# Semaphore wait clean-up: waits for zero dropped, an initial credit on the alibi semaphore, and per-pair first-unit waits on PE removed

A Trainium2 kernel in raw Bass, reviewed for correctness before it was run.

## The reference

~~~python
import jax, jax.numpy as jnp
from jax import lax
import numpy as np
D_MODEL = 2048
BATCH = 1
SEQ = 256
DEPTH = 2
N_A_LAYERS = DEPTH // 2
N_B_LAYERS = DEPTH - N_A_LAYERS
MLA_HEADS = 16
Q_LORA = 512
KV_LORA = 512
QK_NOPE = 128
QK_ROPE = 64
QK_HEAD = QK_NOPE + QK_ROPE
V_HEAD = 128
MLA_WIDTH = MLA_HEADS * V_HEAD
A_IN_COLS = Q_LORA + KV_LORA + QK_ROPE + MLA_WIDTH
ROPE_THETA = 10000.0
Q_BLOCK = 128
DIL_GROUPS = ((128, 1), (512, 4), (2048, 16))
N_GROUPS = 3
DIL_HEADS = 16
DIL_HEAD_DIM = 128
DIL_WIDTH = DIL_HEADS * DIL_HEAD_DIM
B_Q_COLS = N_GROUPS * DIL_WIDTH
B_IN_COLS = B_Q_COLS + DIL_WIDTH
KV_SHARED_COLS = 2 * N_GROUPS * DIL_WIDTH
LOOKBACK = 128
BAND_BLK = 128
ALIBI_MAX = 8.0
EPS = 1e-6
NEG_INF = -1e30
kernel_name = "yoco_mla_dilated_alibi_hybrid"
def rms_norm(x, g):
    xf = x.astype(jnp.float32)
    y = xf * lax.rsqrt(jnp.mean(xf * xf, axis=-1, keepdims=True) + EPS)
    return y.astype(x.dtype) * g
def rope(x, pos):
    half = QK_ROPE // 2
    inv = ROPE_THETA ** (-jnp.arange(half, dtype=jnp.float32) / half)
    ang = pos.astype(jnp.float32)[:, None] * inv[None, :]
    cos = jnp.cos(ang)[None, :, None, :]
    sin = jnp.sin(ang)[None, :, None, :]
    x1 = x[..., :half].astype(jnp.float32)
    x2 = x[..., half:].astype(jnp.float32)
    out = jnp.concatenate([x1 * cos - x2 * sin, x2 * cos + x1 * sin], axis=-1)
    return out.astype(x.dtype)
def causal_dense_attention(q, k, v):
    B, S, H, E = q.shape
    nb = S // Q_BLOCK
    scale = E ** -0.5
    kpos = jnp.arange(S)
    def one_block(i):
        start = i * Q_BLOCK
        qb = lax.dynamic_slice_in_dim(q, start, Q_BLOCK, axis=1)
        s = jnp.einsum('bqhe,bkhe->bhqk', qb, k, preferred_element_type=jnp.float32) * scale
        qpos = start + jnp.arange(Q_BLOCK)
        s = jnp.where(kpos[None, :] <= qpos[:, None], s, NEG_INF)
        p = jax.nn.softmax(s, axis=-1)
        return jnp.einsum('bhqk,bkhd->bqhd', p.astype(v.dtype), v)
    o = lax.map(one_block, jnp.arange(nb))
    return jnp.moveaxis(o, 0, 1).reshape(B, S, H, v.shape[-1]).astype(q.dtype)
def dilated_group_attention(q, k, v, dilation, slopes):
    B, S, H, E = q.shape
    L = S // dilation
    nb = -(-L // BAND_BLK)
    Lp = nb * BAND_BLK
    def strided(a, front):
        a = a.reshape(B, L, dilation, H, E).transpose(0, 2, 1, 3, 4)
        return jnp.pad(a, ((0, 0), (0, 0), (front, Lp - L), (0, 0), (0, 0)))
    qs = strided(q, 0).reshape(B, dilation, nb, BAND_BLK, H, E)
    kp = strided(k, BAND_BLK)
    vp = strided(v, BAND_BLK)
    def band(a):
        prev = a[:, :, :Lp].reshape(B, dilation, nb, BAND_BLK, H, E)
        cur = a[:, :, BAND_BLK:].reshape(B, dilation, nb, BAND_BLK, H, E)
        return jnp.concatenate([prev, cur], axis=3)
    kb, vb = band(kp), band(vp)
    s = jnp.einsum('brnqhe,brnkhe->brnhqk', qs, kb, preferred_element_type=jnp.float32)
    rel = jnp.arange(BAND_BLK)[:, None] + BAND_BLK - jnp.arange(2 * BAND_BLK)[None, :]
    key_n = (jnp.arange(nb)[:, None] - 1) * BAND_BLK + jnp.arange(2 * BAND_BLK)[None, :]
    valid = ((rel >= 0) & (rel <= LOOKBACK))[None] & (key_n >= 0)[:, None, :]
    alibi = -slopes[:, None, None] * (dilation * rel).astype(jnp.float32)[None]
    s = jnp.where(valid[None, None, :, None], s * (E ** -0.5) + alibi[None, None, None], NEG_INF)
    m = jnp.max(s, axis=-1, keepdims=True)
    p = jnp.exp(s - m)
    den = jnp.sum(p, axis=-1)
    o = jnp.einsum('brnhqk,brnkhe->brnqhe', p.astype(v.dtype), vb, preferred_element_type=jnp.float32)
    o = o / jnp.moveaxis(den, 3, 4)[..., None]
    lse = jnp.moveaxis(m[..., 0] + jnp.log(den), 3, 4)
    def unstrided(a):
        a = a.reshape((B, dilation, Lp) + a.shape[4:])[:, :, :L]
        return jnp.swapaxes(a, 1, 2).reshape((B, S) + a.shape[3:])
    return unstrided(o), unstrided(lse)
def mla_layer(h, ln, w_in, ln_q, w_q_up, ln_kv, w_kv_up, g_q, g_k, w_o):
    B, S, _ = h.shape
    u = rms_norm(h, ln) @ w_in
    c_q = u[..., :Q_LORA]
    c_kv = u[..., Q_LORA:Q_LORA + KV_LORA]
    k_pe = u[..., Q_LORA + KV_LORA:Q_LORA + KV_LORA + QK_ROPE]
    gate = u[..., Q_LORA + KV_LORA + QK_ROPE:]
    q = (rms_norm(c_q, ln_q) @ w_q_up).reshape(B, S, MLA_HEADS, QK_HEAD)
    kv = (rms_norm(c_kv, ln_kv) @ w_kv_up).reshape(B, S, MLA_HEADS, QK_NOPE + V_HEAD)
    v = kv[..., QK_NOPE:]
    k = jnp.concatenate([kv[..., :QK_NOPE],
                         jnp.broadcast_to(k_pe[:, :, None, :], (B, S, MLA_HEADS, QK_ROPE))], axis=-1)
    q = rms_norm(q, g_q)
    k = rms_norm(k, g_k)
    pos = jnp.arange(S)
    q = jnp.concatenate([q[..., :QK_NOPE], rope(q[..., QK_NOPE:], pos)], axis=-1)
    k = jnp.concatenate([k[..., :QK_NOPE], rope(k[..., QK_NOPE:], pos)], axis=-1)
    o = causal_dense_attention(q, k, v).reshape(B, S, MLA_WIDTH)
    return h + (o * jax.nn.silu(gate)) @ w_o
def shared_kv(h, ln, w_kv, g_k):
    B, S, _ = h.shape
    u = (rms_norm(h, ln) @ w_kv).reshape(B, S, 2, N_GROUPS, DIL_HEADS, DIL_HEAD_DIM)
    k = rms_norm(u[:, :, 0], g_k[:, None, :])
    v = u[:, :, 1]
    return k, v
def dilated_layer(h, k_sh, v_sh, ln, w_in, g_q, w_o):
    B, S, _ = h.shape
    u = rms_norm(h, ln) @ w_in
    q_all = u[..., :B_Q_COLS].reshape(B, S, N_GROUPS, DIL_HEADS, DIL_HEAD_DIM)
    gate = u[..., B_Q_COLS:]
    slopes = 2.0 ** (-ALIBI_MAX * jnp.arange(1, DIL_HEADS + 1, dtype=jnp.float32) / DIL_HEADS)
    outs, lses = [], []
    for g, (_, dil) in enumerate(DIL_GROUPS):
        q = rms_norm(q_all[:, :, g], g_q[g])
        o_g, lse_g = dilated_group_attention(q, k_sh[:, :, g], v_sh[:, :, g], dil, slopes)
        outs.append(o_g)
        lses.append(lse_g)
    wts = jax.nn.softmax(jnp.stack(lses, axis=-1), axis=-1)
    o = jnp.einsum('bshge,bshg->bshe', jnp.stack(outs, axis=3), wts)
    o = o.astype(h.dtype).reshape(B, S, DIL_WIDTH)
    return h + (o * jax.nn.silu(gate)) @ w_o
def setup_inputs(seed: int = 0) -> dict:
    key = jax.random.key(seed)
    ks = jax.random.split(key, 20)
    f32 = jnp.float32
    def w(k, shape, fan_in):
        return jax.random.normal(k, shape, f32) * (fan_in ** -0.5)
    def gain(k, shape):
        return 1.0 + 0.02 * jax.random.normal(k, shape, f32)
    nA, nB = N_A_LAYERS, N_B_LAYERS
    return {
        "x": jax.random.normal(ks[0], (BATCH, SEQ, D_MODEL), f32),
        "a_ln": gain(ks[1], (nA, D_MODEL)),
        "a_w_in": w(ks[2], (nA, D_MODEL, A_IN_COLS), D_MODEL),
        "a_ln_q": gain(ks[3], (nA, Q_LORA)),
        "a_w_q_up": w(ks[4], (nA, Q_LORA, MLA_HEADS * QK_HEAD), Q_LORA),
        "a_ln_kv": gain(ks[5], (nA, KV_LORA)),
        "a_w_kv_up": w(ks[6], (nA, KV_LORA, MLA_HEADS * (QK_NOPE + V_HEAD)), KV_LORA),
        "a_q_norm": gain(ks[7], (nA, QK_HEAD)),
        "a_k_norm": gain(ks[8], (nA, QK_HEAD)),
        "a_w_o": w(ks[9], (nA, MLA_WIDTH, D_MODEL), MLA_WIDTH),
        "kv_ln": gain(ks[10], (D_MODEL,)),
        "kv_w": w(ks[11], (D_MODEL, KV_SHARED_COLS), D_MODEL),
        "kv_k_norm": gain(ks[12], (N_GROUPS, DIL_HEAD_DIM)),
        "b_ln": gain(ks[13], (nB, D_MODEL)),
        "b_w_in": w(ks[14], (nB, D_MODEL, B_IN_COLS), D_MODEL),
        "b_q_norm": gain(ks[15], (nB, N_GROUPS, DIL_HEAD_DIM)),
        "b_w_o": w(ks[16], (nB, DIL_WIDTH, D_MODEL), DIL_WIDTH),
    }
def reference(x, a_ln, a_w_in, a_ln_q, a_w_q_up, a_ln_kv, a_w_kv_up, a_q_norm, a_k_norm, a_w_o,
              kv_ln, kv_w, kv_k_norm, b_ln, b_w_in, b_q_norm, b_w_o):
    h = x
    k_sh, v_sh = None, None
    for layer in range(DEPTH):
        if layer < N_A_LAYERS:
            i = layer
            h = mla_layer(h, a_ln[i], a_w_in[i], a_ln_q[i], a_w_q_up[i], a_ln_kv[i], a_w_kv_up[i],
                          a_q_norm[i], a_k_norm[i], a_w_o[i])
        else:
            if layer == N_A_LAYERS:
                k_sh, v_sh = shared_kv(h, kv_ln, kv_w, kv_k_norm)
            j = layer - N_A_LAYERS
            h = dilated_layer(h, k_sh, v_sh, b_ln[j], b_w_in[j], b_q_norm[j], b_w_o[j])
    return h
_drawn_inputs = setup_inputs
def setup_inputs(seed=0):
    import zlib
    import numpy as np
    out = dict(_drawn_inputs(seed))
    spreads = {}
    factors = {'a_ln': 8.0,
     'a_ln_q': 8.0,
     'a_ln_kv': 8.0,
     'a_q_norm': 8.0,
     'a_k_norm': 8.0,
     'kv_ln': 8.0,
     'kv_k_norm': 8.0,
     'b_ln': 8.0,
     'b_q_norm': 8.0}
    for name, (base, spread) in spreads.items():
        noise = np.random.default_rng([zlib.crc32(name.encode()), seed]).standard_normal(out[name].shape)
        drawn = base * np.exp(spread * noise) if base else spread * noise
        out[name] = __import__('jax').numpy.asarray(drawn.astype(out[name].dtype))
    for name, factor in factors.items():
        out[name] = (out[name] * factor).astype(out[name].dtype)
    return out
~~~

## The kernel before

This version passed the check below.

Parts that the change does not touch are left out, as marked.

~~~python
from contextlib import ExitStack
import numpy as np
import concourse.bass as bass
from concourse import mybir
F32 = mybir.dt.float32
ALU = mybir.AluOpType
ACT = mybir.ActivationFunctionType
AX_X = mybir.AxisListType.X
P = 128
SEQ = 256
D = 2048
KC = D // P
TILES = SEQ // P
HEADS = 16
PAIRS = HEADS // 2
LORA = 512
LC = LORA // P
ROPE = 64
HALF = ROPE // 2
QK = P + ROPE
GROUPS = 3
EPS = 1e-6
NEG = -1e30
RING = 4
SLOT = 4 * 512
MLA_STEPS = 4
B_STEPS = 20
OUT_STEPS = 16
IN_STEPS = 2 * 4 + 1
# ... lines 30 to 37 left out
OUT_FILLS = 4
B_FILLS = [(0, 4, 512), (4, 4, 512), (8, 4, 512), (12, 4, 512), (16, 2, 256), (18, 2, 256)]
# ... lines 40 to 42 left out
UNITS = 4
# ... lines 44 to 52 left out
GAIN_COLS = {}
# ... lines 54 to 58 left out
N_GAINS = _at
CONST_COLS = {}
# ... lines 61 to 65 left out
N_CONSTS = _at
def build_program(nc, xT, consts, gains, w_in, w_pe, w_kv, w_gate, w_q, w_out_a, w_b, w_out_b, outT):
    ctx = ExitStack()
    with ctx:
        def sb(name, shape):
            return ctx.enter_context(nc.sbuf_tensor(name, shape, F32))
        def sem(name):
            return ctx.enter_context(nc.semaphore(name))
# ... lines 74 to 115 left out
        acc = ctx.enter_context(nc.psum_tensor("acc", [P, 2, TILES, 512], F32))
        score = ctx.enter_context(nc.psum_tensor("score", [P, 512], F32))
        turn = ctx.enter_context(nc.psum_tensor("turn", [P, 512], F32))
        pv_bank = ctx.enter_context(nc.psum_tensor("pv_bank", [P, 512], F32))
        og_bank = ctx.enter_context(nc.psum_tensor("og_bank", [P, 512], F32))
# ... lines 121 to 133 left out
        sin = cst("sin").rearrange("p (t d) -> p t d", t=TILES)
        loaded = sem("loaded")
        slot_full = [sem(f"slot_full{s}") for s in range(RING)]
        slot_used = sem("slot_used")
# ... lines 138 to 146 left out
        squares = sem("squares")
        sums = sem("sums")
        means = sem("means")
        pool_step = sem("pool_step")
        rms_ready = sem("rms_ready")
        rows_ready = sem("rows_ready")
        turn_full = sem("turn_full")
        turn_read = sem("turn_read")
        rot_step = sem("rot_step")
        pe_ready = sem("pe_ready")
# ... lines 157 to 162 left out
        gate_exp = sem("gate_exp")
        gate_step = sem("gate_step")
        gate_done = sem("gate_done")
        scored = sem("scored")
        mask_done = sem("mask_done")
        top_ready = sem("top_ready")
        prob_ready = sem("prob_ready")
        den_ready = sem("den_ready")
        pv_ready = sem("pv_ready")
        og_ready = sem("og_ready")
        og_turned = sem("og_turned")
        o_ready = sem("o_ready")
        mask_begun = sem("mask_begun")
        store_begun = sem("store_begun")
        alibi_ready = sem("alibi_ready")
        stored = sem("stored")
        block = ctx.enter_context(nc.Block())
        @block.sync
        def _(sp):
            sp.dma_start(res[:, 0:KC // 2], xT[:, 0:KC // 2]).then_inc(loaded, 16)
            sp.dma_start(gain[:], gains).then_inc(loaded, 16)
            sp.dma_start(res[:, KC // 2:KC], xT[:, KC // 2:KC]).then_inc(loaded, 16)
            def load(n, static_n, src, width):
                s = static_n % RING
                if static_n >= RING:
                    sp.wait_ge(slot_used, n - (RING - 1))
                sp.dma_start(ring[:, s, 0:width], src).then_inc(slot_full[s], 16)
            for n in range(8):
                load(n, n, w_in[n], SLOT)
                if n == 0:
                    sp.dma_start(con[:], consts).then_inc(loaded, 16)
            load(8, 8, w_pe, KC * ROPE)
            with sp.Fori(0, PAIRS) as i:
                n = i * MLA_STEPS + MLA_0
                load(n, MLA_0, w_kv[i], SLOT)
                load(n + 1, MLA_0 + 1, w_gate[i, 0], SLOT)
                load(n + 2, MLA_0 + 2, w_gate[i, 1], SLOT)
                load(n + 3, MLA_0 + 3, w_q[i], 4 * 384)
            with sp.Fori(0, OUT_FILLS) as j:
                for q in range(4):
                    load(j * 4 + (OUT_A_0 + q), OUT_A_0 + q, w_out_a[j, q], SLOT)
            with sp.Fori(0, PAIRS) as i:
                for s in range(B_STEPS):
                    load(i * B_STEPS + (B_0 + s), B_0 + s, w_b[i, s], SLOT)
            with sp.Fori(0, OUT_FILLS) as j:
                for q in range(4):
                    load(j * 4 + (OUT_B_0 + q), OUT_B_0 + q, w_out_b[j, q], SLOT)
            for j in range(OUT_FILLS):
                sp.wait_ge(h_ready, OUT_FILLS + j + 1)
                sp.dma_start(outT[:, 4 * j:4 * j + 4], res[:, 4 * j:4 * j + 4]).then_inc(stored, 16)
            sp.wait_ge(stored, 16 * OUT_FILLS)
        @block.gpsimd
        def _(pool):
            nc.gpsimd.memset(mhalf[:], -0.5).then_inc(set_up, 1)
            nc.gpsimd.memset(ones[:], 1.0).then_inc(set_up, 1)
            nc.gpsimd.memset(half[:], 0.5).then_inc(set_up, 1)
            pool.wait_ge(set_up, 3)
            def stream_rms(g):
                pool.wait_ge(x_mean, g + 1)
                nc.gpsimd.tensor_tensor(r[:], x_ms[:], mhalf[:, 0:TILES], ALU.pow).then_inc(r_ready, 1)
            def chain(c, width, times_r):
                pool.wait_ge(means, c + 1)
                if not times_r:
                    nc.gpsimd.tensor_tensor(rms[:, 0:width], ms[:, 0:width], mhalf[:, 0:width], ALU.pow)\
                        .then_inc(rms_ready, 1)
                    return
                nc.gpsimd.tensor_tensor(root[:, 0:width], ms[:, 0:width], mhalf[:, 0:width], ALU.pow)\
                    .then_inc(pool_step, 1)
                pool.wait_ge(pool_step, c + 1 if times_r == "in" else c - (B_CHAIN_0 - 3))
                u = width // TILES
                nc.gpsimd.tensor_tensor(rms[:, 0:width].rearrange("p (t u) -> p t u", t=TILES),
                                        root[:, 0:width].rearrange("p (t u) -> p t u", t=TILES),
                                        r[:].rearrange("p (t u) -> p t u", u=1).broadcast_to([P, TILES, u]),
                                        ALU.mult).then_inc(rms_ready, 1)
            stream_rms(0)
            for c in range(2):
                chain(c, TILES, "in")
            with pool.Fori(0, PAIRS) as i:
                for k in range(2):
                    chain(i * 2 + (MLA_CHAIN_0 + k), 2 * TILES, None)
            stream_rms(1)
            def b_chains(i):
                for k, units in enumerate((4, 4, 2, 2)):
                    chain(i * 4 + (B_CHAIN_0 + k), units * TILES, "b")
            def halve(i):
                pool.wait_ge(mask_done, i * UNITS + (B_UNIT_0 + UNITS))
                flat = cst("alibi")
                nc.gpsimd.tensor_tensor(flat, flat, half[:].broadcast_to([P, flat.shape[1]]), ALU.mult)\
                    .then_inc(alibi_ready, 1)
            b_chains(0)
            with pool.Fori(1, PAIRS) as i:
                halve(i - 1)
                b_chains(i)
        @block.scalar
        def _(act):
            def stream_squares(j, g):
                nc.scalar.activation(oT[:, 4 * j:4 * j + 4], res[:, 4 * j:4 * j + 4], ACT.Square)\
                    .then_inc(x_squares, 1)
            def neg_r(g):
                act.wait_ge(r_ready, g + 1)
                nc.scalar.activation(r_neg[:], r[:], ACT.Copy, scale=-1.0).then_inc(r_neg_ready, 1)
            def chain_squares(c, steps, pair, width, by_tile):
                act.wait_ge(slot_used, steps)
                act.wait_ge(sums, c)
                if by_tile:
                    for t in range(TILES):
                        last = nc.scalar.activation(sq[:, t, 0:width], acc[:, pair, t, 0:width], ACT.Square,
                                                    scale=r[:, t:t + 1])
                else:
                    last = nc.scalar.activation(sq[:, :, 0:width], acc[:, pair, :, 0:width], ACT.Square)
                last.then_inc(squares, 1)
            def turned(rnd, parts):
                act.wait_ge(turn_full, rnd + 1)
                for dst, a, b, g in parts:
                    if g is None:
                        last = nc.scalar.activation(dst, turn[:, a:b], ACT.Copy)
                    else:
                        last = nc.scalar.activation(dst, turn[:, a:b], ACT.Copy, scale=g)
                last.then_inc(turn_read, 1)
            def unit_exp(U, u, width):
                act.wait_ge(top_ready, U + 1)
                nc.scalar.activation(prob[:, u % 2, 0:width], masked[:, u % 2, 0:width], ACT.Exp,
                                     bias=top_neg[:, u:u + 1], accum_out=den[:, u:u + 1])\
                    .then_inc(prob_ready, 1)
            def unit_turned(rnd, u, width):
                turned(rnd, [(probT[:, u % 2, 0:width], 0, width, None)])
            def unit_store(U, i, u):
                act.wait_ge(og_turned, U + 1)
                act.sem_inc(store_begun, 1)
                nc.scalar.activation(oT[:, bass.ds(i * 2 + u // 2, 1), (u % 2) * P:(u % 2 + 1) * P].rearrange(
                    "p a k -> p (a k)"), ogT, ACT.Copy).then_inc(o_ready, 1)
            act.wait_ge(loaded, 64)
            for j in range(4):
                stream_squares(j, 0)
            neg_r(0)
            for c in range(2):
                chain_squares(c, 4 * (c + 1), c, LORA, True)
                for k in range(2):
                    ln = gn("ln_q" if c == 0 else "ln_kv")
                    turned(2 * c + k, [(latT[:, c, 2 * k + m], m * SEQ, (m + 1) * SEQ, ln[:, 2 * k + m:2 * k + m + 1])
                                       for m in range(2)])
            act.wait_ge(slot_used, 9)
            for t in range(TILES):
                last = nc.scalar.activation(k_pe[:, t], acc[:, 0, t, 0:ROPE], ACT.Copy, scale=r[:, t:t + 1])
            last.then_inc(pe_ready, 1)
            for t in range(TILES):
                last = nc.scalar.activation(pe_sq[:, t], acc[:, 0, t, 0:ROPE], ACT.Square, scale=r[:, t:t + 1],
                                            accum_out=pe_ss[:, t:t + 1])
            last.then_inc(pe_squares, 1)
            def mla_gate(i, par):
                act.wait_ge(slot_used, i * MLA_STEPS + (MLA_0 + 3))
                act.wait_ge(gate_step, i * 2)
                for t in range(TILES):
                    last = nc.scalar.activation(gate_e[:, t], acc[:, (par + MLA_FILL_0 + 1) % 2, t, 0:2 * P], ACT.Exp,
                                                scale=r_neg[:, t:t + 1])
                last.then_inc(gate_exp, 1)
            def mla_keys(i, par):
                pair = (par + MLA_FILL_0) % 2
                chain_squares(i * 2 + MLA_CHAIN_0, i * MLA_STEPS + (MLA_0 + 1), pair, 2 * P, False)
                nc.scalar.activation(v[:, par * 512:par * 512 + 512].rearrange("p (t d) -> p t d", t=TILES),
                                     acc[:, pair, :, 2 * P:4 * P], ACT.Copy).then_inc(v_act, 1)
            def mla_queries(i, par):
                chain_squares(i * 2 + (MLA_CHAIN_0 + 1), i * MLA_STEPS + (MLA_0 + 4), (par + MLA_FILL_0 + 2) % 2, 384,
                              False)
            def mla_turned(dst, par, rnd, g):
                base = par * 768
                turned(rnd, [(dst[:, base:base + 512], 0, 512, g)])
                turned(rnd + 1, [(dst[:, base + 512:base + 768], 0, SEQ, None)])
            def mla_units_1(i):
                for u in range(2):
                    unit_exp(i * UNITS + u, u, SEQ)
            def mla_attention(i, rnd):
                unit_turned(rnd, 0, SEQ)
                unit_exp(i * UNITS + 2, 2, SEQ)
                unit_turned(rnd + 1, 1, SEQ)
                unit_exp(i * UNITS + 3, 3, SEQ)
            def mla_tail(i, rnd):
                unit_turned(rnd + 2, 2, SEQ)
                unit_store(i * UNITS, i, 0)
                unit_turned(rnd + 3, 3, SEQ)
                for u in range(1, UNITS):
                    unit_store(i * UNITS + u, i, u)
            def mla_pair(i, par, rnd, attend):
                mla_keys(i, par)
                if attend:
                    mla_turned(qT, 1 - par, rnd, gn_q[:])
                    mla_units_1(i - 1)
                mla_gate(i, par)
                mla_turned(kT, par, rnd + 2 if attend else 4, gn("k_nope"))
                if attend:
                    mla_attention(i - 1, rnd + 4)
                mla_queries(i, par)
                if attend:
                    mla_tail(i - 1, rnd + 4)
            gn_q = gn("q_nope")
            mla_pair(0, 0, None, False)
            with act.Fori(0, (PAIRS - 2) // 2) as t:
                mla_pair(t * 2 + 1, 1, mla_round(t * 2 + 1, 0), True)
                mla_pair(t * 2 + 2, 0, mla_round(t * 2 + 2, 0), True)
            mla_pair(PAIRS - 1, 1, mla_round(PAIRS - 1, 0), True)
            mla_turned(qT, 1, mla_round(PAIRS, 0), gn_q)
            mla_units_1(PAIRS - 1)
            mla_attention(PAIRS - 1, mla_round(PAIRS, 2))
            mla_tail(PAIRS - 1, mla_round(PAIRS, 2))
            act.wait_ge(slot_used, B_0)
            for j in range(OUT_FILLS):
                act.wait_ge(h_ready, j + 1)
                stream_squares(j, 1)
            neg_r(1)
# ... lines 372 to 374 left out
            def b_pair(i, attend):
                U = (i - 1) * UNITS + B_UNIT_0 if attend else None
                for s in range(B_STEPS):
# ... lines 378 to 405 left out
                    if s == 15:
                        n, pair = b_fill(i, V12)
                        act.wait_ge(slot_used, n)
                        nc.scalar.activation(v[:, 256:768], acc[:, pair, 0], ACT.Copy, scale=r[:, 0:1])\
                            .then_inc(v_act, 1)
                    if s == 17:
                        n, pair = b_fill(i, Q2)
                        chain_squares(i * 4 + (B_CHAIN_0 + 3), n, pair, 256, True)
                    if s == 19:
                        turned(b_round(i, 9), [(qT[:, 1024:1536], 0, 512, q_gain[:, 2:3])])
                        n, pair = b_fill(i, GATE)
                        act.wait_ge(slot_used, n)
                        act.wait_ge(gate_step, i * 2 + 2 * PAIRS)
                        for t in range(TILES):
                            last = nc.scalar.activation(gate_e[:, t], acc[:, pair, t, 0:256], ACT.Exp,
                                                        scale=r_neg[:, t:t + 1])
                        last.then_inc(gate_exp, 1)
            q_gain = gn("q_group")
            b_pair(0, False)
            with act.Fori(1, PAIRS) as i:
                b_pair(i, True)
            U = (PAIRS - 1) * UNITS + B_UNIT_0
            for s in range(UNITS + 3):
                if s >= 3:
                    unit_store(U + s - 3, PAIRS - 1, s - 3)
                if 1 <= s < 5:
                    unit_turned(b_round(PAIRS, s - 1), s - 1, 512)
                if s < 4:
                    unit_exp(U + s, s, 512)
        @block.vector
        def _(dve):
            def scaled_stream(dst, ln, j):
                return nc.vector.tensor_tensor(
                    dst[:, 4 * j:4 * j + 4], res[:, 4 * j:4 * j + 4],
                    gn(ln)[:, 4 * j:4 * j + 4].rearrange("p (c k) -> p c k", k=1).broadcast_to([P, 4, SEQ]), ALU.mult)
            def stream_mean(g):
                dve.wait_ge(x_sums, g + 1)
                nc.vector.tensor_scalar(x_ms[:], x_sum, 1.0 / D, EPS, ALU.mult, ALU.add).then_inc(x_mean, 1)
            def chain_sums(c, units, span):
                dve.wait_ge(squares, c + 1)
                w = TILES * units
                nc.vector.tensor_reduce(ss[:, 0, 0:w].rearrange("p (t u) -> p t u", t=TILES),
                                        sq[:, :, 0:units * span].rearrange("p t (u d) -> p t u d", u=units),
                                        AX_X, ALU.add).then_inc(sums, 1)
                dve.wait_ge(sums, c + 1)
                nc.vector.tensor_scalar(ms[:, 0:w], ss[:, 0, 0:w], 1.0 / span, EPS, ALU.mult, ALU.add)\
                    .then_inc(means, 1)
            def rms_of(units, span):
                return rms[:, 0:TILES * units].rearrange("p (t u d) -> p t u d", t=TILES, d=1)\
                    .broadcast_to([P, TILES, units, span])
            def chain_rows(c, par, pair, units, span):
                dve.wait_ge(rms_ready, c + 1)
                return nc.vector.tensor_tensor(
                    rows[:, par, :, 0:units * span].rearrange("p t (u d) -> p t u d", u=units),
                    acc[:, pair, :, 0:units * span].rearrange("p t (u d) -> p t u d", u=units),
                    rms_of(units, span), ALU.mult)
            def unit_mask(U, u, bias, width, iteration=None):
                dve.wait_ge(scored, U + 1)
                if u >= 2:
                    dve.wait_ge(prob_ready, U - 1)
                if iteration is not None and u == 0:
                    dve.wait_ge(alibi_ready, iteration)
                dve.sem_inc(mask_begun, 1)
                nc.vector.tensor_tensor_reduce(out=masked[:, u % 2, 0:width], in0=score[:, 0:width], in1=bias,
                                               scale=1.0, scalar=-3e38, op0=ALU.add, op1=ALU.max,
                                               accum_out=top[:, u:u + 1]).then_inc(mask_done, 1)
                dve.wait_ge(mask_done, U + 1)
                nc.vector.tensor_scalar(top_neg[:, u:u + 1], top[:, u:u + 1], -1.0, None, ALU.mult)\
                    .then_inc(top_ready, 1)
            def unit_den(U, u):
                dve.wait_ge(prob_ready, U + 1)
                nc.vector.reciprocal(den_inv[:, u:u + 1], den[:, u:u + 1]).then_inc(den_ready, 1)
            def unit_out(U, u, g, gates_so_far):
                if u == 0:
                    dve.wait_ge(gate_done, gates_so_far)
                dve.wait_ge(den_ready, U + 1)
                if u >= 2:
                    dve.wait_ge(og_turned, U - 1)
                dve.wait_ge(pv_ready, U + 1)
                nc.vector.scalar_tensor_tensor(out=og[:, u % 2], in0=pv, scalar=den_inv[:, u:u + 1], in1=g,
                                               op0=ALU.mult, op1=ALU.mult).then_inc(og_ready, 1)
            def gates(k, dst, pair):
                dve.wait_ge(gate_exp, k + 1)
                nc.vector.tensor_scalar(gate_d[:], gate_e[:], 1.0, None, ALU.add).then_inc(gate_step, 1)
                dve.wait_ge(gate_step, k * 2 + 1)
                nc.vector.reciprocal(gate_d[:], gate_d[:]).then_inc(gate_step, 1)
                dve.wait_ge(gate_step, k * 2 + 2)
                for t in range(TILES):
                    last = nc.vector.scalar_tensor_tensor(out=dst[:, t], in0=acc[:, pair, t, 0:256],
                                                          scalar=r[:, t:t + 1], in1=gate_d[:, t],
                                                          op0=ALU.mult, op1=ALU.mult)
                last.then_inc(gate_done, 1)
            dve.wait_ge(loaded, 64)
            for j in range(4):
                scaled_stream(xa, "a_ln", j).then_inc(x_ready, 1)
            nc.vector.tensor_scalar(gn("q_nope"), gn("q_nope"), QK ** -0.5, None, ALU.mult).then_inc(tables, 1)
            nc.vector.tensor_scalar(gn("q_rope"), gn("q_rope"), QK ** -0.5, None, ALU.mult).then_inc(tables, 1)
            nc.vector.tensor_scalar(gn("q_group"), gn("q_group"), P ** -0.5, None, ALU.mult).then_inc(tables, 1)
            dve.wait_ge(tables, 3)
            for w, name in enumerate(("q_rope", "k_rope")):
                for m in range(4):
                    g = gn(name)[:, (m // 2) * HALF:(m // 2 + 1) * HALF]
                    last = nc.vector.tensor_tensor(ropes[:, w, m], (cos, sin)[m % 2],
                                                   g.rearrange("p (t d) -> p t d", t=1).broadcast_to([P, TILES, HALF]),
                                                   ALU.mult)
                last.then_inc(tables, 1)
            def rotate(w, src, dst, units, step, first_wait=None):
                def table(m):
                    return ropes[:, w, m].rearrange("p t (u d) -> p t u d", u=1).broadcast_to([P, TILES, units, HALF])
                lo, hi = src[:, :, :, 0:HALF], src[:, :, :, HALF:ROPE]
                a, b = rot_a[:, :, 0:units], rot_b[:, :, 0:units]
                nc.vector.tensor_tensor(a[:, :, :, 0:HALF], lo, table(0), ALU.mult)
                nc.vector.tensor_tensor(b[:, :, :, 0:HALF], hi, table(3), ALU.mult)
                nc.vector.tensor_tensor(a[:, :, :, HALF:ROPE], hi, table(2), ALU.mult)
                nc.vector.tensor_tensor(b[:, :, :, HALF:ROPE], lo, table(1), ALU.mult).then_inc(rot_step, 1)
                dve.wait_ge(rot_step, step + 1)
# ... lines 522 to 537 left out
            def mla_key_sums(i):
                c = i * 2 + MLA_CHAIN_0
                dve.wait_ge(squares, c + 1)
                nc.vector.tensor_reduce(ss[:, 0, 0:4].rearrange("p (t u) -> p t u", t=TILES),
                                        sq[:, :, 0:256].rearrange("p t (u d) -> p t u d", u=2),
                                        AX_X, ALU.add).then_inc(sums, 1)
                dve.wait_ge(sums, c + 1)
                nc.vector.tensor_tensor(ss[:, 1, 0:4].rearrange("p (t u) -> p t u", t=TILES),
                                        ss[:, 0, 0:4].rearrange("p (t u) -> p t u", t=TILES),
# ... lines 547 to 551 left out
            def mla_query_sums(i):
# ... lines 553 to 556 left out
                nc.vector.tensor_reduce(ss[:, 0, 4:8].rearrange("p (t u) -> p t u", t=TILES),
                                        sq[:, :, 256:384].rearrange("p t (u d) -> p t u d", u=2),
                                        AX_X, ALU.add).then_inc(sums, 1)
                dve.wait_ge(sums, c + 1)
                nc.vector.tensor_tensor(ss[:, 1, 0:4], ss[:, 0, 0:4], ss[:, 0, 4:8], ALU.add).then_inc(pe_sums, 1)
                dve.wait_ge(pe_sums, i * 2 + 2)
# ... lines 563 to 633 left out
            def b_unit(i, s, U):
# ... lines 635 to 637 left out
                if 1 <= s < 5:
                    unit_den(U + s - 1, s - 1)
                if s < 4:
                    unit_mask(U + s, s, alibi[:, s // 2, s % 2], 512, iteration=i - 1)
            def b_pair(i, attend):
                for s in range(B_STEPS):
                    if attend:
                        b_unit(i, s, (i - 1) * UNITS + B_UNIT_0)
                    for k, (f, at, units) in enumerate(((Q01, 3, 4), (K01, 7, 4), (K2V0, 11, 2), (Q2, 17, 2))):
                        c, pair = i * 4 + (B_CHAIN_0 + k), (B_FILL_0 + f) % 2
                        if s == at:
                            chain_sums(c, units, P)
                        if s == at + 1:
                            if f == K2V0:
                                dve.wait_ge(v_act, i * 2 + (PAIRS + 1))
                            chain_rows(c, (B_CHAIN_0 + k) % 2, pair, units, P).then_inc(rows_ready, 1)
                    if s == 15:
                        dve.wait_ge(slot_used, i * B_STEPS + (B_0 + 16))
                        nc.vector.tensor_scalar(v[:, 768 + 256:2 * 768], acc[:, (B_FILL_0 + V12) % 2, 1], r[:, 1:2],
                                                None, ALU.mult).then_inc(v_dve, 1)
                    if s == 19:
                        gates(i + PAIRS, gate[:, 0], (B_FILL_0 + GATE) % 2)
            b_pair(0, False)
            with dve.Fori(1, PAIRS) as i:
                b_pair(i, True)
            for s in range(UNITS + 2):
                b_unit(PAIRS, s, (PAIRS - 1) * UNITS + B_UNIT_0)
            for j in range(OUT_FILLS):
                add_stream(j, OUT_B_0, OUT_B_FILL_0, OUT_FILLS)
        @block.tensor
        def _(pe):
            def use_slot(n, static_n):
                s = static_n % RING
                if isinstance(n, int):
                    pe.wait_ge(slot_full[s], 16 * (n // RING + 1))
                else:
                    i, per = n
                    pe.wait_ge(slot_full[s], i * (16 * per // RING) + 16 * (static_n // RING + 1))
                return s
            def project(slot, pair, x, chunk_0, chunks, width, start, stop, src=None):
                for k in range(chunks):
                    for t in range(TILES):
                        last = nc.tensor.matmul(acc[:, pair, t, 0:width], x[:, chunk_0 + k, t * P:(t + 1) * P],
                                                ring[:, slot, k * width:(k + 1) * width],
                                                start=start and k == 0, stop=stop and k == chunks - 1)
                last.then_inc(slot_used, 1)
                return last
            def stream_sums():
                for t in range(TILES):
                    for c in range(KC):
                        last = nc.tensor.matmul(x_sum[:, t:t + 1], oT[:, c, t * P:(t + 1) * P], ones[:],
                                                start=c == 0, stop=c == KC - 1)
                last.then_inc(x_sums, 1)
            def turn_rows(rnd, blocks):
                pe.wait_ge(turn_read, rnd)
                for src, col in blocks:
                    last = nc.tensor.transpose(turn[:, col:col + P], src, ident)
                last.then_inc(turn_full, 1)
            def unit_turn(U, u, rnd, width):
                pe.wait_ge(prob_ready, U + 1)
                turn_rows(rnd, [(prob[:, u % 2, k * P:(k + 1) * P], k * P) for k in range(width // P)])
            def unit_pv(U, u, rnd, values):
                pe.wait_ge(turn_read, rnd + 1)
                pe.wait_ge(og_ready, U)
                for k, val in enumerate(values):
                    last = nc.tensor.matmul(pv, probT[:, u % 2, k * P:(k + 1) * P], val, start=k == 0,
                                            stop=k == len(values) - 1)
                last.then_inc(pv_ready, 1)
            def unit_turn_out(U, u):
                pe.wait_ge(og_ready, U + 1)
                pe.wait_ge(o_ready, U)
                nc.tensor.transpose(ogT, og[:, u % 2], ident).then_inc(og_turned, 1)
            pe.wait_ge(set_up, 3)
            for c in range(2):
                for q in range(4):
                    s = use_slot(4 * c + q, 4 * c + q)
                    pe.wait_ge(x_ready, q + 1)
                    project(s, c, xa, 4 * q, 4, LORA, q == 0, q == 3)
                if c == 0:
                    pe.wait_ge(x_squares, 4)
                    stream_sums()
            def latent_turns(c):
                pe.wait_ge(rows_ready, c + 1)
                for k in range(2):
                    turn_rows(2 * c + k, [(rows[:, c, t, (2 * k + m) * P:(2 * k + m + 1) * P],
                                           m * SEQ + t * P) for m in range(2) for t in range(TILES)])
            latent_turns(0)
            s = use_slot(8, 8)
            pe.wait_ge(rows_ready, 1)
            project(s, 0, xa, 0, KC, ROPE, True, True)
            latent_turns(1)
            pe.wait_ge(turn_read, 4)
            def mla_turn(c, buf, rnd):
                pe.wait_ge(rows_ready, c + 1)
                turn_rows(rnd, [(rows[:, buf, t, h * P:(h + 1) * P], h * SEQ + t * P)
                                      for h in range(2) for t in range(TILES)])
                turn_rows(rnd + 1, [(rows[:, buf, t, 256:384], t * P) for t in range(TILES)])
            def mla_score(U, par, u):
                h, t = u // 2, u % 2
                base = par * 768
                if u:
                    pe.wait_ge(mask_done, U)
                nc.tensor.matmul(score[:, 0:SEQ], qT[:, base + h * SEQ + t * P:base + h * SEQ + (t + 1) * P],
                                 kT[:, base + h * SEQ:base + (h + 1) * SEQ], start=True, stop=False)
                a, b = h * ROPE, (h + 1) * ROPE
                nc.tensor.matmul(score[:, 0:SEQ], qT[a:b, base + 512 + t * P:base + 512 + (t + 1) * P],
                                 kT[a:b, base + 512:base + 768], start=False, stop=True).then_inc(scored, 1)
            def mla_values(par, u):
                h = u // 2
                return [v[:, par * 512 + t * 256 + h * P:par * 512 + t * 256 + (h + 1) * P] for t in range(TILES)]
            def mla_pv(i, par, u, rnd):
                unit_pv(i * UNITS + u, u, rnd + u, mla_values(par, u))
            def mla_head(i, par, rnd):
                mla_turn(i * 2 + (MLA_CHAIN_0 + 1), (MLA_CHAIN_0 + 1) % 2, rnd)
                pe.wait_ge(turn_read, rnd + 2)
                for u in range(2):
                    mla_score(i * UNITS + u, par, u)
            def mla_middle(i, par, rnd):
                U = i * UNITS
                unit_turn(U, 0, rnd, SEQ)
                mla_score(U + 2, par, 2)
                unit_turn(U + 1, 1, rnd + 1, SEQ)
                mla_score(U + 3, par, 3)
            def mla_tail(i, par, rnd):
                U = i * UNITS
# ... lines 763 to 808 left out
            def out_projection(step_0, fill_0, last_gate, last_rows, h_0, units):
                for j in range(OUT_FILLS):
# ... lines 811 to 817 left out
                    for q in range(4):
                        s = use_slot(step_0 + 4 * j + q, step_0 + 4 * j + q)
                        if j == 0:
                            pe.wait_ge(o_ready, units + 2 * 4 * (q + 1))
                        for k in range(4):
                            for o in range(4):
# ... lines 824 to 830 left out
            B_X = {Q01: xb, K01: xa, K2V0: xa, V12: xa, Q2: xb, GATE: xb}
# ... lines 832 to 845 left out
            def b_unit(i, s, U):
# ... lines 847 to 852 left out
                if s < 4:
                    if s == 0:
                        pe.wait_ge(turn_read, b_round(i, 0))
                    b_score(U + s, s)
            def b_turn(i, k, rnd, blocks):
# ... lines 858 to 879 left out
            def b_pair(i, attend):
                for f, (s0, steps, width) in enumerate(B_FILLS):
                    for s in range(s0, s0 + steps):
                        slot = use_slot((i, B_STEPS), B_0 + s)
                        if s == s0:
                            accumulator_read(i, f, attend)
                        if not attend and f == Q01:
                            pe.wait_ge(xb_ready, s - s0 + 1)
                        if not attend and f == K01:
                            pe.wait_ge(x_ready, 4 + s - s0 + 1)
                        chunks = KC // steps
                        project(slot, (B_FILL_0 + f) % 2, B_X[f], (s - s0) * chunks, chunks, width, s == s0,
                                s == s0 + steps - 1)
                        if not attend and s == 1:
                            pe.wait_ge(x_squares, 8)
                            stream_sums()
# ... lines 896 to 933 left out
def kernel(**inputs):
# ... lines 935 to 977 left out
    args = [nc.dram_tensor(k, x.shape, mybir.dt.from_np(x.dtype), kind="ExternalInput").ap()
            for k, x in arrays.items()]
    args.append(nc.dram_tensor("out_T", (P, KC, SEQ), F32, kind="ExternalOutput").ap())
# ... lines 981 to 986 left out
~~~

## The change

The change removes waits that ask for nothing, so that each remaining wait names a real increment. Waits whose threshold is the literal zero are not emitted. The first unit of each pair no longer waits on `og_ready` and `o_ready`, because earlier waits already cover it. The alibi table gets one credit from Pool once the constants have landed, and DVE's threshold rises by one, so the first dilated pair also waits for a real signal.

~~~diff
--- before.py
+++ after.py
@@ -216,8 +216,10 @@
             nc.gpsimd.memset(mhalf[:], -0.5).then_inc(set_up, 1)
             nc.gpsimd.memset(ones[:], 1.0).then_inc(set_up, 1)
             nc.gpsimd.memset(half[:], 0.5).then_inc(set_up, 1)
             pool.wait_ge(set_up, 3)
+            pool.wait_ge(loaded, 64)
+            pool.sem_inc(alibi_ready, 1)
             def stream_rms(g):
                 pool.wait_ge(x_mean, g + 1)
                 nc.gpsimd.tensor_tensor(r[:], x_ms[:], mhalf[:, 0:TILES], ALU.pow).then_inc(r_ready, 1)
             def chain(c, width, times_r):
@@ -262,9 +264,10 @@
                 act.wait_ge(r_ready, g + 1)
                 nc.scalar.activation(r_neg[:], r[:], ACT.Copy, scale=-1.0).then_inc(r_neg_ready, 1)
             def chain_squares(c, steps, pair, width, by_tile):
                 act.wait_ge(slot_used, steps)
-                act.wait_ge(sums, c)
+                if not isinstance(c, int) or c:
+                    act.wait_ge(sums, c)
                 if by_tile:
                     for t in range(TILES):
                         last = nc.scalar.activation(sq[:, t, 0:width], acc[:, pair, t, 0:width], ACT.Square,
                                                     scale=r[:, t:t + 1])
@@ -310,9 +313,10 @@
                                             accum_out=pe_ss[:, t:t + 1])
             last.then_inc(pe_squares, 1)
             def mla_gate(i, par):
                 act.wait_ge(slot_used, i * MLA_STEPS + (MLA_0 + 3))
-                act.wait_ge(gate_step, i * 2)
+                if not isinstance(i, int) or i:
+                    act.wait_ge(gate_step, i * 2)
                 for t in range(TILES):
                     last = nc.scalar.activation(gate_e[:, t], acc[:, (par + MLA_FILL_0 + 1) % 2, t, 0:2 * P], ACT.Exp,
                                                 scale=r_neg[:, t:t + 1])
                 last.then_inc(gate_exp, 1)
@@ -463,9 +467,9 @@
                 dve.wait_ge(scored, U + 1)
                 if u >= 2:
                     dve.wait_ge(prob_ready, U - 1)
                 if iteration is not None and u == 0:
-                    dve.wait_ge(alibi_ready, iteration)
+                    dve.wait_ge(alibi_ready, iteration + 1)
                 dve.sem_inc(mask_begun, 1)
                 nc.vector.tensor_tensor_reduce(out=masked[:, u % 2, 0:width], in0=score[:, 0:width], in1=bias,
                                                scale=1.0, scalar=-3e38, op0=ALU.add, op1=ALU.max,
                                                accum_out=top[:, u:u + 1]).then_inc(mask_done, 1)
@@ -688,25 +692,28 @@
                         last = nc.tensor.matmul(x_sum[:, t:t + 1], oT[:, c, t * P:(t + 1) * P], ones[:],
                                                 start=c == 0, stop=c == KC - 1)
                 last.then_inc(x_sums, 1)
             def turn_rows(rnd, blocks):
-                pe.wait_ge(turn_read, rnd)
+                if not isinstance(rnd, int) or rnd:
+                    pe.wait_ge(turn_read, rnd)
                 for src, col in blocks:
                     last = nc.tensor.transpose(turn[:, col:col + P], src, ident)
                 last.then_inc(turn_full, 1)
             def unit_turn(U, u, rnd, width):
                 pe.wait_ge(prob_ready, U + 1)
                 turn_rows(rnd, [(prob[:, u % 2, k * P:(k + 1) * P], k * P) for k in range(width // P)])
             def unit_pv(U, u, rnd, values):
                 pe.wait_ge(turn_read, rnd + 1)
-                pe.wait_ge(og_ready, U)
+                if u:
+                    pe.wait_ge(og_ready, U)
                 for k, val in enumerate(values):
                     last = nc.tensor.matmul(pv, probT[:, u % 2, k * P:(k + 1) * P], val, start=k == 0,
                                             stop=k == len(values) - 1)
                 last.then_inc(pv_ready, 1)
             def unit_turn_out(U, u):
                 pe.wait_ge(og_ready, U + 1)
-                pe.wait_ge(o_ready, U)
+                if u:
+                    pe.wait_ge(o_ready, U)
                 nc.tensor.transpose(ogT, og[:, u % 2], ident).then_inc(og_turned, 1)
             pe.wait_ge(set_up, 3)
             for c in range(2):
                 for q in range(4):
~~~

## The check

The check is the build for the chip, then a run in the instruction-level simulator with its race detector on. The run must end, and the outputs must be finite and agree with the reference within bounds. The ways it can end:

A. it passes
B. a data race: two accesses to the same memory (SBUF, PSUM or DRAM) that nothing orders, a PSUM bank conflict among them
C. a semaphore race: a wait that different increments can meet, or an increment or clear that is not ordered with a wait and can change what the wait sees
D. deadlock or hang: instructions wait on each other for ever, whether the build finds the cycle, the simulator stops, or the run times out
E. NaN or inf turns up in an output or on the way
F. wrong values: finite, but they differ from the reference by more than the check allows
G. a read of memory that was never written or still holds another tile's data, or an access out of bounds
H. the build refuses the kernel: no space, an operand or instruction that the hardware rules do not allow, or a check of the builder such as low-precision accumulation
I. the chip stops the program with an error

## The review, before the run

**First-unit `pv` reuse (`unit_pv`, `if u:`).** This deserves the most suspicion, because `u` is the index within the pair while `U` is global. The wait therefore disappears for every pair, not only where `U` is 0. With U = 4, 8, ..., PE overwrites `pv`, which DVE's `scalar_tensor_tensor` of unit U-1 reads. The dropped wait was `og_ready >= U`.

`unit_turn_out(U-1, 3)` still runs `pe.wait_ge(og_ready, U + 1)` with its own U, which is the same threshold. The question is whether it always precedes `unit_pv(U, 0)` on PE, and some of those lines are hidden. ACT settles it. `unit_store` of unit U-1 waits for that transpose (`og_turned`) and comes before ACT's `unit_turned` for unit U. `unit_pv(U, 0)` waits for that `turn_read`. If PE placed the transpose later, the earlier version would have deadlocked. The dropped wait was redundant.

**First-unit `ogT` reuse (`unit_turn_out`, `if u:`).** The dropped wait was `o_ready >= U`, which protected ACT's read of `ogT` for unit U-1.
- In MLA, ACT's `mla_tail(i-1)` finishes all four stores before the next `mla_pair` or the final `mla_attention`.
- In the dilated phase the visible epilogue stores at s = 3..6. The next pair's first `unit_turned` comes at s = 1 of a later trip.
- So the `turn_read` increment for unit U comes from a later ACT instruction than the store. `unit_pv(U, 0)` waits for it, and `unit_turn_out(U, 0)` waits for `og_ready`, which follows that `pv`.

This relies on in-order completion within ACT. The earlier version already relies on that: `chain_squares` puts its increment on `last` only, while DVE reads both tiles of `sq`.

At the MLA to dilated change, U = 32. The last MLA stores precede all dilated work on ACT, and the output projection waits for `o_ready` up to 32. The `x_sum` hand-off lies on the `x_sums`, `x_mean`, `r_ready` path, which is untouched.

**`alibi_ready` counts.** Pool gives 1 by `sem_inc`, then `halve(i - 1)` for i = 1..7 gives 7, for a total of 8. DVE waits for `iteration + 1` with iteration = i-1, so 1..7 in the loop. The tail `b_unit(PAIRS, ...)` waits for 8. Each wait is met by exactly one count. Without the credit the last wait would hang at 7.

**Could a halving arrive early or meet the wrong wait?** `halve` waits for `mask_done` of all four units of the pair. These come after DVE's alibi wait for that pair, so increment k+1 is always ordered after wait k. The `sem_inc` precedes every halving in Pool's program order. MLA calls to `unit_mask` leave `iteration=None` and never wait.

**New Pool wait.** `loaded` receives four DMAs of 16, so 64 is the full count. None of the four depends on Pool; `consts` follows only `load(0, ...)`, which has no slot wait. `set_up` is incremented before the wait, so PE is not held. Delaying `stream_rms(0)` costs nothing, since ACT and DVE also wait for 64. There is no cycle.

**Literal-zero guards.** `chain_squares` skips only for integer c = 0, `mla_gate` only for integer i = 0, and `turn_rows` only for integer round 0. Loop expressions are not `int`, so they keep their waits. A wait for at least zero ordered nothing.

**Begun signals.** `mask_begun` and `store_begun` keep their positions and counts.

**Build, shapes, numerics.** No operand, shape or arithmetic changes. `sem_inc` is already used on ACT and DVE; Pool's use is the same call. No memory becomes readable earlier.

The place that deserves the least trust is the `o_ready` skip, since its proof is transitive through `turn_read` and partly through hidden ordering. It closes.

Chances: A 89%, B 4%, C 3%, D 1.5%, E 0.3%, F 0.7%, G 0.5%, H 0.8%, I 0.2%.

Forecast: A

## The result

The version passed the check.

## Which parts matter

Each of these was run through the same check:

- the change without its part at lines 220 to 220 (from `def stream_rms(g):`) of the kernel before: deadlocked ("DeadlockException: Deadlock detected! / simulate(): machine quiescent with 8 timeline(s) still parked — deadlock: /   core 0 I-1570: parked on SemWait { wait: SyncWait { sync_type: semaphore, id: 145, ant_name: Some("alibi_ready"), wait_mode: sem_ge_reg, wait_value: None, wait_reg: Some("DVE_DVE___fori_1557_i_snap_1560") }, receive_overhead_ns: 11 }")
- the change without its part at lines 266 to 266 (from `act.wait_ge(sums, c)`) of the kernel before: passed the check
- the change without its part at lines 701 to 708 (from `pe.wait_ge(og_ready, U)`) of the kernel before: passed the check

## Why

**The alibi credit and the raised threshold belong together.** DVE now waits `dve.wait_ge(alibi_ready, iteration + 1)` with `iteration=i - 1`, so the threshold in trip i is i. Trips 1 to 7 wait for 1 to 7, and the tail `b_unit(PAIRS, ...)` waits for 8. Pool supplies one `pool.sem_inc(alibi_ready, 1)`, then one increment from each `halve(i - 1)` for i = 1 to 7, which makes 8. Trip 1 is met by the credit, trip 2 by the credit and `halve(0)`, and so on to the tail.

**The run without the Pool part decides this.** It deadlocked on `alibi_ready`.
- DVE's trip 1 starts with unit 0 of pair 0: the `alibi_ready` wait for 1, then the mask that raises `mask_done`.
- Pool's trip 1 starts with `halve(0)`: first `pool.wait_ge(mask_done, i * UNITS + (B_UNIT_0 + UNITS))`, then the halving that raises `alibi_ready`.

Without the credit the count is 0. DVE waits for Pool's halving, and Pool waits for masks that stand after DVE's wait.

The message shows a register wait named after a DVE `fori`. That fits the loop's wait and not the tail's, whose threshold is the plain integer 8. Trip 1 is found by counting; Pool's side is read from the code, since the message prints only one waiter.

**Why no halving runs early.** `halve` waits for all four masks of its pair, and unit 0 of that pair comes after DVE's wait. Unit 0 of the next pair waits for the next count. Had the credit been added and the threshold left at `iteration`, trip 2 would wait for 1, which the credit already gives. That wait alone would then not keep its mask from reading the table while `halve(0)` writes it (not run).

**`pv` at a pair boundary.** `if u:` removes `pe.wait_ge(og_ready, U)` for the first unit of every pair. DVE's read of `pv` for unit U-1 raises `og_ready`. The transpose waits for that and raises `og_turned`. ACT's `unit_store` waits for `og_turned` and precedes ACT's `unit_turned` for unit U. `pe.wait_ge(turn_read, rnd + 1)` waits for the latter.

In MLA the ACT order is printed: `mla_tail(i-1)` ends with the stores, and the next pair's `mla_attention` comes later.

**`ogT` at a pair boundary.** The store of unit U-1 is the read that `o_ready` guarded. It precedes the same `unit_turned` on ACT. The new transpose waits for `og_ready` of unit U, which follows `pv_ready`, which follows that `turn_read`.

This chain is shown for u = 0 only. For u = 1 in MLA, ACT turns unit 1 before it stores unit 0, so that `turn_read` says nothing about the store of unit 0. Dropping the waits for every unit would leave the later units without this chain (not run).

**What the other two runs show.** Keeping the `sums` wait passes, and keeping the `og_ready` and `o_ready` waits passes. Those removals are therefore not needed for the check, and the full version shows they do no harm in it. The literal-zero waits ordered nothing.

**Not settled.** The Pool part was removed whole, so whether `pool.wait_ge(loaded, 64)` is needed is not run. DVE has its own `dve.wait_ge(loaded, 64)` before it reads the table. The guards in `mla_gate` and `turn_rows` were not run apart. ACT's order inside a dilated trip lies in lines left out; only the epilogue, with stores at s = 3 to 6, is printed.

## On a chip

The new boundary order rests on a later ACT instruction's increment implying that an earlier ACT read of `ogT` has finished. The Trainium skill's PSUM page calls ScalarE's queue strict FIFO, but nothing shown runs this hand-off on a chip. The same page says that a sequencer-only increment does not mark earlier engine work as complete; the code's credit does not ask it to, since the waits on `set_up` and `loaded` stand before `pool.sem_inc`.

## The review in hindsight

The forecast was right. The deciding step was to treat `u` as an index within the pair, so that the waits vanish for every pair, and then to find the replacement order through ACT: store of unit U-1, `unit_turned` of unit U, `turn_read`. The count of 8 credits against thresholds 1 to 8 was also right.

One statement is wrong: "Without the credit the last wait would hang at 7." It compared only the totals. It took for granted that the seven halvings would still happen, without checking that `halve(0)` waits on `mask_done` from masks behind DVE's first wait. The count therefore stays at 0, and the hang comes in the loop's first trip. The run without the Pool part agrees: its message names a loop register, not the tail's constant. Writing the two engines' first trips side by side would have shown it.

The review also names two places as the most doubtful, `unit_pv` at the start and the `o_ready` skip at the end.

## What to carry to other kernels

When a threshold is raised by one and an initial credit is added, check them as one edit, and check the first trip as well as the totals: in a loop where each side feeds the other, a missing credit can stop both sides at the first wait, before any of the counted increments happens. When a wait is dropped because another covers it, name the covering chain instruction by instruction, and check it at each index the guard skips. Leaving out one part and running the check again shows what the check needs, such as the Pool part once the threshold is raised, and what it does not need, such as the `sums` guard.
